# A change to a kernel

A Trainium2 kernel in raw Bass. Each change is traced through the code before it is run; then its result is given, and at the end why.

## The inputs

From the reference program:

~~~python
D_MODEL = 1024
BATCH = 1
SEQ = 512
DEPTH = 1
CHUNK = 64
Q_BLOCK = 128
EPS = 1e-6
NEG_INF = -1e30
MLA_HEADS = 8
MLA_Q_RANK = 384
MLA_KV_RANK = 256
MLA_NOPE_DIM = 64
MLA_ROPE_DIM = 32
MLA_V_DIM = 64
ROPE_BASE = 10000.0
SWA_Q_HEADS = 16
SWA_KV_HEADS = 2
SWA_GROUP = SWA_Q_HEADS // SWA_KV_HEADS
SWA_HEAD_DIM = 64
SWA_WINDOW = 128
SWA_WINDOW_CHUNKS = SWA_WINDOW // CHUNK
REL_BUCKETS = 32
REL_MAX_DIST = 128
D_FF = 2816
N_BRANCHES = 2
IN_SIZES = (MLA_Q_RANK, MLA_KV_RANK, MLA_ROPE_DIM,
            SWA_Q_HEADS * SWA_HEAD_DIM, SWA_KV_HEADS * SWA_HEAD_DIM, SWA_KV_HEADS * SWA_HEAD_DIM)
D_IN = sum(IN_SIZES)
IN_SPLIT_POINTS = tuple(int(s) for s in np.cumsum(IN_SIZES)[:-1])
MLA_OUT = MLA_HEADS * MLA_V_DIM
SWA_OUT = SWA_Q_HEADS * SWA_HEAD_DIM
kernel_name = "chunk_causal_hybrid_mla_swa_block"
_drawn_inputs = setup_inputs
def setup_inputs(seed: int = 0) -> dict:
    key = jax.random.key(seed)
    ks = jax.random.split(key, 24)
    def dense(k, fan_in, fan_out):
        return jax.random.normal(k, (DEPTH, fan_in, fan_out), jnp.float32) * fan_in ** -0.5
    def gain(k, dim):
        return 1.0 + 0.01 * jax.random.normal(k, (DEPTH, dim), jnp.float32)
    return {
        "x": jax.random.normal(ks[0], (BATCH, SEQ, D_MODEL), jnp.float32),
        "ffn1_norm": gain(ks[1], D_MODEL),
        "ffn1_w1": dense(ks[2], D_MODEL, D_FF),
        "ffn1_w3": dense(ks[3], D_MODEL, D_FF),
        "ffn1_w2": dense(ks[4], D_FF, D_MODEL),
        "mix_norm": gain(ks[5], D_MODEL),
        "w_in": dense(ks[6], D_MODEL, D_IN),
        "mla_q_norm": gain(ks[7], MLA_Q_RANK),
        "mla_w_uq": dense(ks[8], MLA_Q_RANK, MLA_HEADS * (MLA_NOPE_DIM + MLA_ROPE_DIM)),
        "mla_kv_norm": gain(ks[9], MLA_KV_RANK),
        "mla_w_ukv": dense(ks[10], MLA_KV_RANK, MLA_HEADS * (MLA_NOPE_DIM + MLA_V_DIM)),
        "rel_table": 0.5 * jax.random.normal(ks[11], (REL_BUCKETS, SWA_Q_HEADS), jnp.float32),
        "swa_sinks": 0.5 * jax.random.normal(ks[12], (DEPTH, SWA_Q_HEADS), jnp.float32),
        "w_gate": dense(ks[13], D_MODEL, N_BRANCHES * D_MODEL),
        "w_o_mla": dense(ks[14], MLA_OUT, D_MODEL),
        "w_o_swa": dense(ks[15], SWA_OUT, D_MODEL),
        "w_out": dense(ks[16], D_MODEL, D_MODEL),
        "ffn2_norm": gain(ks[17], D_MODEL),
        "ffn2_w1": dense(ks[18], D_MODEL, D_FF),
        "ffn2_w3": dense(ks[19], D_MODEL, D_FF),
        "ffn2_w2": dense(ks[20], D_FF, D_MODEL),
        "final_norm": 1.0 + 0.01 * jax.random.normal(ks[21], (D_MODEL,), jnp.float32),
    }
def setup_inputs(seed=0):
    import zlib
    import numpy as np
    out = dict(_drawn_inputs(seed))
    spreads = {}
    factors = {'ffn1_norm': 8.0,
     'mix_norm': 8.0,
     'mla_q_norm': 22.916,
     'mla_kv_norm': 25.453,
     'swa_sinks': 8.0,
     'ffn2_norm': 47.033,
     'final_norm': 30.078,
     'rel_table': 3.924}
    for name, (base, spread) in spreads.items():
        noise = np.random.default_rng([zlib.crc32(name.encode()), seed]).standard_normal(out[name].shape)
        drawn = base * np.exp(spread * noise) if base else spread * noise
        out[name] = __import__('jax').numpy.asarray(drawn.astype(out[name].dtype))
    for name, factor in factors.items():
        out[name] = (out[name] * factor).astype(out[name].dtype)
    return out
~~~

## The kernel

This version passes the check below. Parts that the changes do not touch are left out, as marked.

~~~python
import concourse.bass as bass
from concourse import mybir
from contextlib import ExitStack
import numpy as np
D, S, FF = 1024, 512, 2816
P = 128
KD = D // P
EPS = 1e-6
CHUNK = 64
NC = S // CHUNK
TT = S // P
NEG = -1e30
QR, KVR, ROPE, NOPE, VD = 384, 256, 32, 64, 64
MH = 8
SH, SKV, SD = 16, 2, 64
SG = SH // SKV
BUCKETS, MAX_DIST = 32, 128
BAND = 2 * CHUNK
NDIST = BAND + CHUNK - 1
PARTS = (8, 8, 6)
UNIT = 8 * P
LINE = 4 * S
STAGED, SPLIT = 4, 2
U_KS, U_VS, U_QS, U_FILL, U_OA, U_OB, U_OUT, U_MIX = 0, 1, 2, 10, 36, 40, 48, 56
G_QS, G_FILL, G_OA, G_OB, G_OUT, G_MIX = 2, 10, 49, 57, 65, 73
FFN_UNITS = 2 * sum(PARTS) + KD * len(PARTS)
MIX_U = MIX_G = FFN_UNITS
FFN2_U, FFN2_G = MIX_U + U_MIX, MIX_G + G_MIX
# ... lines 29 to 35 stand in the diff
FIRST = ((0, 4), (4, 8))
WARM, WARM_COLS = 5, 256
EARLY_GATES = 5
GATE_SLOTS = (2, 5, 16, 4, 0) + tuple(range(6, 16)) + (1,)
W_STEPS, M_STEPS = NC * 2, MH * TT
STEPS = W_STEPS + M_STEPS
# ... lines 42 to 79 left out
    if kind in ("latent", "gate"):
        return (kind, t) if part == 1 else None
    return (kind, part) if kind in ("sum", "kpe") else (kind, t) if kind in ("uk", "uv", "uq") else None
# ... lines 83 to 107 left out
    return MIX_G + g
def used_up(kind, t, part):
    unit = UNIT_AT.get(unit_of(kind, t))
    return unit if unit is not None and LAST_PIECE[unit][0] == (kind, t, part) else None
# ... lines 112 to 118 stand in the diff
    ALU, ACT, AX = mybir.AluOpType, mybir.ActivationFunctionType, mybir.AxisListType
    bias_rows = nc.dram_tensor("bias_rows", [SH, CHUNK, NDIST], f32)
    with ExitStack() as ctx:
        def sb(name, shape, dt=f32, scope=ctx, align=32):
            return scope.enter_context(nc.sbuf_tensor(name, shape, dt, align_bytes=align))
        def sem(name):
            return ctx.enter_context(nc.semaphore(name))
        var, rstd, corr, minus_half = (sb(n, [P, TT]) for n in ("var", "rstd", "corr", "minus_half"))
        gain = sb("gain", [P, 4 * KD + 5, 1])
# ... lines 128 to 131 left out
        idn = sb("idn", [P, P])
        one = sb("one", [P, P])
# ... lines 134 to 138 left out
        staged = sb("staged", [P, STAGED, UNIT])
        rms = sb("rms", [P, S])
        acc = sb("acc", [P, 2, S])
        sq = sb("sq", [P, 2, S])
        root_sq = sb("root_sq", [P, S])
        lat_root = acc[:, 0, :]
        rope_sb = sb("rope_sb", [P, S])
        bias = sb("bias", [P, SG // 2, SKV, BAND])
        with ExitStack() as ffn:
            h_hi = sb("h_hi", [P, max(PARTS), S], f32r, ffn, align=LINE)
            h_lo = sb("h_lo", [P, max(PARTS), S], f32r, ffn, align=LINE)
            a_rms = sb("a_rms", [P, 2, S], f32, ffn)
            silu = sb("silu", [P, 2, S], f32, ffn)
            hid = sb("hid", [P, 2, S], f32, ffn)
            hot = sb("hot", [BUCKETS, NDIST], f32, ffn)
            rel = sb("rel", [BUCKETS, SH], f32, ffn)
            rel_rows = sb("rel_rows", [SH, NDIST], f32, ffn)
# ... lines 156 to 162 stand in the diff
            lat_half = sb("lat_half", [P, S], f32, r)
            lat_hi = sb("lat_hi", [P, 5, S], f32r, r, align=LINE)
            lat_lo = sb("lat_lo", [P, 5, S], f32r, r, align=LINE)
        with ExitStack() as r:
# ... lines 167 to 183 left out
        bank = [ctx.enter_context(nc.psum_tensor(f"bank{b}", [P, S], f32)) for b in range(8)]
        O_BANK, S_BANK, T_BANK, RMS_BANK = 2, 4, 6, 6
# ... lines 186 to 191 left out
        def group_bank(n):
            return bank[(n + (BANK_TURN if n >= MIX_G + G_OA else 0)) % 4]
        staged_in = [sem(f"staged_in{n}") for n in range(STAGED)]
        hi_done, lo_done = sem("hi_done"), sem("lo_done")
        grp_ready = sem("grp_ready")
        grp_read = sem("grp_read")
        x_in = [sem(f"x_in{n}") for n in range(KD)]
        gain_in, const_in, rel_in, half_ready, table_in = (
            sem("gain_in"), sem("const_in"), sem("rel_in"), sem("half_ready"), sem("table_in"))
        first_in = [sem(f"first_in{n}") for n in range(2)]
        first_hi, first_lo, zero_made, early_in = sem("first_hi"), sem("first_lo"), sem("zero_made"), sem("early_in")
        xg_hi_done, xg_ready = sem("xg_hi_done"), sem("xg_ready")
        sq_done, acc_done, acc_clear = sem("sq_done"), sem("acc_done"), sem("acc_clear")
        ss_ready, root_ready = sem("ss_ready"), sem("root_ready")
        lat_log, lat_rooted, lat_step, lat_scaled = sem("lat_log"), sem("lat_rooted"), sem("lat_step"), sem("lat_scaled")
        q_hi_done, q_ready, rstd_step, q_scaled = sem("q_hi_done"), sem("q_ready"), sem("rstd_step"), sem("q_scaled")
        x_log, x_root, x_root_step, rms_ready = sem("x_log"), sem("x_root"), sem("x_root_step"), sem("rms_ready")
        tanh_done, silu_step, h_hi_done, h_ready = sem("tanh_done"), sem("silu_step"), sem("h_hi_done"), sem("h_ready")
        rel_banked, rel_copied, rows_out, bias_in = sem("rel_banked"), sem("rel_copied"), sem("rows_out"), sem("bias_in")
        lat_hi_done, lat_ready = sem("lat_hi_done"), sem("lat_ready")
        kpe_step, kpe_ready, kpe_spread, ks_clear = sem("kpe_step"), sem("kpe_ready"), sem("kpe_spread"), sem("ks_clear")
        rope_in, q_spread = sem("rope_in"), [sem(f"q_spread{n}") for n in range(MH // 2)]
        kpe_weights = sem("kpe_weights")
        vband_banked, vband_ready = sem("vband_banked"), sem("vband_ready")
        sink_turned = sem("sink_turned")
        s_ready, s_step, max_ready, exp_done = sem("s_ready"), sem("s_step"), sem("max_ready"), sem("exp_done")
        den_step, swa_rden = sem("den_step"), sem("swa_rden")
        swa_probs, mla_probs = sem("swa_probs"), sem("mla_probs")
        t_ready, t_read, pv_done, o_read = sem("t_ready"), sem("t_read"), sem("pv_done"), sem("o_read")
        swa_hi_done, swa_ready = sem("swa_hi_done"), sem("swa_ready")
        om_hi_done, om_ready = sem("om_hi_done"), sem("om_ready")
        gate_tanh = sem("gate_tanh")
        sum_made, sum_hi_done, sum_ready = sem("sum_made"), sem("sum_hi_done"), sem("sum_ready")
        end_hi_done, end_lo_done = sem("end_hi_done"), sem("end_lo_done")
# ... lines 226 to 231 stand in the diff
        sq_base = [sum(NORM_TILES[:n]) for n in range(6)]
        norm_width = (D, D, KVR, QR, D)
        summed_at = {NORM_X1: (ss_ready, 1), NORM_MIX: (ss_ready, 2), NORM_KV: (grp_ready, MIX_G + GROUP_AT["sum", "kv"] + 1),
                     NORM_Q: (grp_ready, MIX_G + GROUP_AT["sum", "q"] + 1), NORM_X2: (ss_ready, 3)}
        X_NORMS = (NORM_X1, NORM_MIX, NORM_X2)
        LATENT_NORMS = (NORM_KV, NORM_Q)
        EPS_PART = EPS * D / P
# ... lines 239 to 247 stand in the diff
            for i in range(first):
                body(i)
            if n - last - first == 1:
                body(first)
            elif n - last > first:
                with eng.Fori(first, n - last) as i:
# ... lines 254 to 259 left out
        def half_cols(half):
            return slice(half * HALF, (half + 1) * HALF)
        def norm_rows(t):
            return slice(t * P, (t + 1) * P)
        def query_keys(i):
            return (i + 1) * P
        def m_step(n):
# ... lines 267 to 272 stand in the diff
            return slice(FIRST[n][0] * P, FIRST[n][1] * P)
        def first_split(u, n):
            return slice(u * UNIT + FIRST[n][0] * P, u * UNIT + FIRST[n][1] * P)
        def first_load(eng, u, n):
            signal = staged_in[u] if n == 1 else first_in[u]
            rows = slice(n * P // 2, (n + 1) * P // 2)
            src = (ffn1_w1, ffn1_w3)[u][0][rows, :].rearrange("a (b c) -> (a b) c", b=2)
            eng.dma_start(staged[:, u, first_cols(n)], src).then_inc(signal, 16)
        block = ctx.enter_context(nc.Block())
        @block.sync
        def _(sp):
            def load(src, u, i=0):
                wait_past(sp, lo_done, u - STAGED + 1 + 4 * i)
                cols = int(np.prod(src.shape[1:]))
                sp.dma_start(staged[:, u % STAGED, 0:cols], src).then_inc(staged_in[u % STAGED], 16)
# ... lines 288 to 330 left out
            sp.wait_ge(rows_out, 16)
            for half in range(2):
                for pair in range(SG // 2):
                    src = bass.AP(bias_rows, (2 * pair + half) * CHUNK * NDIST + CHUNK - 1,
                                  [[NDIST - 1, CHUNK], [SG * CHUNK * NDIST, SKV], [1, BAND]])
                    sp.dma_start(bias[half * CHUNK:(half + 1) * CHUNK, pair], src).then_inc(bias_in, 16)
# ... lines 337 to 345 left out
            def spread_query(n):
                sp.wait_ge(grp_read, MIX_G + GROUP_AT["uq", Q_ROPE[n]] + 1)
# ... lines 348 to 353 left out
            for (kind, t), w in UNIT_AT.items():
                if w == UNIT_AT["uk", 0]:
                    sp.wait_ge(lat_step, 3)
                    sp.dma_start(root_sq[:, :], rope_2).then_inc(rope_in, 16)
                elif w == UNIT_AT["gate", 3]:
                    sp.wait_ge(kpe_ready, 1)
                    sp.dma_start(km[NOPE:P, 1:MH, :], km[NOPE:P, 0:1, :].to_broadcast([P - NOPE, MH - 1, S]))\
                        .then_inc(kpe_spread, 16)
                elif w == UNIT_AT["uq", 1]:
                    spread_query(0)
# ... lines 364 to 377 stand in the diff
                if n >= 2:
                    pool.wait_ge(*summed_at[n - 2])
                if n == NORM_X2:
                    pool.wait_ge(lat_scaled, 1)
                pool.memset(acc[:, n % 2, :], EPS_PART if n in X_NORMS else 0.0).then_inc(acc_clear, 1)
            def add_square(n, t, i=0):
# ... lines 384 to 387 left out
                pool.tensor_tensor(acc[:, n % 2, :], acc[:, n % 2, :], sq[:, s % 2, :], ALU.add)\
                    .then_inc(acc_done, 1)
            def root(n):
                pool.wait_ge(grp_read, summed_at[n][1])
                pool.wait_ge(half_ready, 1)
# ... lines 393 to 399 stand in the diff
                            pool.wait_ge(h_hi_done, fb + j + 1 + 2 * i)
                            pool.tensor_tensor(h_lo[:, 2 * i + j, :], hid[:, (fb + j) % 2, :],
                                               h_hi[:, 2 * i + j, :].bitcast(f32), ALU.subtract)\
                                .then_inc(h_ready, 1)
# ... lines 404 to 425 left out
            def normalise(n):
                alone(swa_probs, n + 1)
                pool.wait_ge(swa_rden, n + 1)
                tiles = probs[:, n % 2, :].rearrange("p (t k) -> p t k", t=4)
                pool.tensor_tensor(tiles, tiles, rden[:, n % 2, :].unsqueeze(2).to_broadcast([P, 4, P]), ALU.mult)\
                    .then_inc(swa_probs, 1)
            def filler(kind, t, part):
                rope_rows = slice(NOPE, P)
                if kind == "latent" and part == 1:
                    n, first = (NORM_KV, 0) if t < 2 else (NORM_Q, 2)
# ... lines 436 to 454 left out
            def summed_lo(i):
                for j in range(4):
                    pool.wait_ge(sum_hi_done, j + 1 + 4 * i)
                    pool.tensor_tensor(sum_at(4 * i + j, 1), gsum[:, j % 2, :],
                                       sum_at(4 * i + j, 0).bitcast(f32), ALU.subtract).then_inc(sum_ready, 1)
            loop(pool, 2, summed_lo, first=1)
# ... lines 461 to 476 stand in the diff
            act.wait_ge(half_ready, 1)
            nc.scalar.activation(corr[:, :], minus_half[:, :], ACT.Copy).then_inc(table_in, 1)
            def split_hi(u, i=0):
                if isinstance(i, int) and u + 4 * i >= LAST_U:
                    end_split(u + 4 * i - LAST_U)
                    return
                act.wait_ge(staged_in[u % STAGED], 16 * (u // STAGED + 1) + 16 * i)
                if not (isinstance(i, int) and u + 4 * i < 2 * SPLIT):
                    act.wait_ge(grp_ready, groups_by(u - SPLIT) + 4 * i)
                nc.scalar.activation(w_hi[:, u % SPLIT, :], staged[:, u % STAGED, :], ACT.Copy).then_inc(hi_done, 1)
            def square(n, src, t, i=0):
                s = sq_base[n] + t
                nc.scalar.activation(sq[:, s % 2, :], src, ACT.Square).then_inc(sq_done, 1)
            def square_free(n, t, i=0):
                wait_past(act, acc_done, sq_base[n] + t - 1 + 4 * i)
            def scale_hi(layer, t, i=0):
                k = 4 * i + t
                nc.scalar.activation(xg_hi[:, k, :], x[:, k, :], ACT.Copy,
                                     scale=gain[:, layer * KD + k, :]).then_inc(xg_hi_done, 1)
            def up_tile(u, g, f, j, i):
                split_hi(u + SPLIT, i)
                act.wait_ge(grp_read, g + 1 + 4 * i)
                nc.scalar.activation(silu[:, j, :], a_rms[:, j, :], ACT.Tanh, scale=0.5).then_inc(tanh_done, 1)
                split_hi(u + 1 + SPLIT, i)
                act.wait_ge(grp_read, g + 2 + 4 * i)
                nc.scalar.activation(h_hi[:, 2 * i + j, :], hid[:, j, :], ACT.Copy).then_inc(h_hi_done, 1)
# ... lines 503 to 509 stand in the diff
                    split_hi(u + j + SPLIT, i)
                    if n is None:
                        continue
# ... lines 513 to 517 left out
            def x_norm_root(n, ahead=()):
# ... lines 519 to 521 left out
                act.wait_ge(ss_ready, X_NORMS.index(n) + 1)
                nc.scalar.activation(rms[:, :], bank[RMS_BANK][:, :], ACT.Ln, scale=1.0 / D).then_inc(x_log, 1)
                act.wait_ge(x_log, X_NORMS.index(n) + 1)
                nc.scalar.activation(rms[:, :], rms[:, :], ACT.Exp, scale=-0.5).then_inc(x_root, 1)
            def ffn_program(u, g, fb, of, n, layer):
                for p, nf in enumerate(PARTS):
# ... lines 528 to 530 left out
                    if p == 0:
# ... lines 532 to 535 left out
                        for j in range(2):
# ... lines 537 to 542 left out
                            nc.scalar.activation(h_hi[:, j, :], hid[:, j, :], ACT.Copy).then_inc(h_hi_done, 1)
# ... lines 544 to 550 left out
                    end = p == len(PARTS) - 1
# ... lines 552 to 578 left out
            def exponentials(n):
# ... lines 580 to 583 left out
                if n < W_STEPS:
                    nc.scalar.activation(sinkd[:, n % 2, :], sinkd[:, n % 2, :], ACT.Exp)
                    for t in range(4):
                        e = nc.scalar.activation(probs[:, n % 2, t * P:(t + 1) * P], b[:, t * P:(t + 1) * P], ACT.Exp,
                                                 bias=nmax[:, n % 2, t:t + 1], accum_out=den[:, n % 2, t:t + 1])
                    e.then_inc(exp_done, 1)
                else:
                    i = m_step(n)[1]
                    keys = query_keys(i)
                    nc.scalar.activation(probs[:, n % 2, 0:keys], b[:, 0:keys], ACT.Exp, bias=nmax[:, n % 2, 0:1],
                                         scale=q_scale[:, i:i + 1], accum_out=den[:, n % 2, 0:1]).then_inc(exp_done, 1)
# ... lines 595 to 617 left out
            def filler(kind, t, part):
                if kind == "latent" and part == 1:
                    n, first = (NORM_KV, 0) if t < 2 else (NORM_Q, 2)
# ... lines 621 to 698 left out
            def swa_hi(k):
                act.wait_ge(grp_ready, g + G_OA)
                nc.scalar.activation(xg_hi[:, k, :].rearrange("p (c q) -> p c q", c=NC), qs[:, k // 2, :, k % 2, :],
                                     ACT.Copy).then_inc(swa_hi_done, 1)
# ... lines 703 to 706 left out
            def ob_tiles(i):
                for j in range(4):
                    split_hi(u + U_OB + j + SPLIT, i)
                    act.wait_ge(sum_made, j + 1 + 4 * i)
                    nc.scalar.activation(sum_at(4 * i + j, 0), gsum[:, j % 2, :], ACT.Copy).then_inc(sum_hi_done, 1)
            loop(act, 2, ob_tiles, first=1)
            loop(act, 2, lambda i: down_tiles(u + U_OUT, g + G_OUT, NORM_X2, 2, i))
            ffn_program(FFN2_U, FFN2_G, sum(PARTS), NORM_X2, None, None)
# ... lines 715 to 750 stand in the diff
                    return
                dve.wait_ge(hi_done, u + 1 + 4 * i)
                nc.vector.tensor_tensor(w_lo[:, u % SPLIT, :], staged[:, u % STAGED, :],
                                        w_hi[:, u % SPLIT, :].bitcast(f32), ALU.subtract).then_inc(lo_done, 1)
# ... lines 755 to 765 left out
            def query_scales():
# ... lines 767 to 780 left out
                nc.vector.tensor_scalar(q_minus[:, :], rstd[:, :], -M_SCALE, None, ALU.mult).then_inc(q_scaled, 1)
                dve.wait_ge(q_scaled, 1)
            def newton(r, sums, half_squared, step, done, signal):
                nc.vector.tensor_tensor(half_squared, r, r, ALU.mult).then_inc(step, 1)
                dve.wait_ge(step, 2 * done + 1)
                nc.vector.scalar_tensor_tensor(out=half_squared, in0=sums, scalar=-0.5 / D, in1=half_squared,
                                               op0=ALU.mult, op1=ALU.mult).then_inc(step, 1)
                dve.wait_ge(step, 2 * done + 2)
                nc.vector.scalar_tensor_tensor(out=r, in0=half_squared, scalar=1.5, in1=r, op0=ALU.add, op1=ALU.mult)\
                    .then_inc(signal, 1)
                dve.wait_ge(signal, done + 1)
# ... lines 792 to 824 left out
            def ffn_program(u, g, fb, layer, n, bring=None):
                for p, nf in enumerate(PARTS):
# ... lines 827 to 854 left out
                    end = p == len(PARTS) - 1
# ... lines 856 to 905 left out
            def scores(n):
# ... lines 907 to 914 left out
                if n < W_STEPS:
                    c, kv = n // 2, n % 2
                    tiles = b[:, :].rearrange("p (t k) -> p t k", t=4)
# ... lines 918 to 1080 left out
            for d in range(KD):
                dve.wait_ge(swa_hi_done, d + 1)
                nc.vector.tensor_tensor(xg_lo[:, d, :].rearrange("p (c q) -> p c q", c=NC), qs[:, d // 2, :, d % 2, :],
                                        xg_hi[:, d, :].bitcast(f32).rearrange("p (c q) -> p c q", c=NC),
                                        ALU.subtract).then_inc(swa_ready, 1)
# ... lines 1086 to 1092 left out
            def ob_tiles(i):
                for j in range(4):
# ... lines 1095 to 1103 left out
                    nc.vector.tensor_tensor(gsum[:, j % 2, :], gate_at(2 * k), gate_at(2 * k + 1), ALU.add)\
                        .then_inc(sum_made, 1)
            loop(dve, 2, ob_tiles, first=1)
            loop(dve, 2, lambda i: down_tiles(u + U_OUT, g + G_OUT, 0.5, 2, i))
# ... lines 1108 to 1137 stand in the diff
                wh, wl = w_hi[:, u % SPLIT, w_cols], w_lo[:, u % SPLIT, w_cols]
                nc.tensor.matmul(o, wh, hi, start=start, stop=False)
                nc.tensor.matmul(o, wh, lo, start=False, stop=False)
                return nc.tensor.matmul(o, wl, hi, start=False, stop=stop)
            def unit_ready(u, i=0):
                pe.wait_ge(lo_done, u + 1 + 4 * i)
# ... lines 1144 to 1146 left out
            def product(u, g, src, nk, i=0, arrive=None):
                unit_ready(u, i)
                o = bank_free(g, i)[:, :]
                for k in range(nk):
                    if arrive:
                        pe.wait_ge(arrive[0], arrive[1] + k + 1)
                    last = three(o, slice(k * P, (k + 1) * P), u, *src(k), k == 0, k == nk - 1)
                last.then_inc(grp_ready, 1)
            def pair_product(u, g, src, nk, i=0, arrive=None):
                for half in range(2):
                    for j in range(2):
# ... lines 1158 to 1160 left out
                        for k in range(half * nk // 2, (half + 1) * nk // 2):
                            if arrive and j == 0:
                                pe.wait_ge(arrive[0], arrive[1] + k + 1)
                            last = three(group_bank(g + j)[:, :], slice(k * P, (k + 1) * P), u + j, *src(k),
                                         k == 0, k == nk - 1)
                        if half == 1:
                            last.then_inc(grp_ready, 1)
# ... lines 1168 to 1178 left out
            def sum_squares(n, b, signal):
                pe.wait_ge(acc_done, sq_base[n + 1])
                for t in range(TT):
                    last = nc.tensor.matmul(b[:, t:t + 1], acc[:, n % 2, norm_rows(t)], one[:, 0:1],
# ... lines 1183 to 1217 left out
            def first_pair():
                for pair in range(KD // 2):
                    for j in range(2):
# ... lines 1221 to 1229 left out
                        for k in (2 * pair, 2 * pair + 1):
# ... lines 1231 to 1238 left out
                            last = nc.tensor.matmul(bank[j][:, :], first_wlo[:, cols], xg_hi[:, k, :],
# ... lines 1240 to 1247 left out
            def band_scores(c):
# ... lines 1249 to 1254 left out
                for pair in range(SG // 2):
                    for kv in range(SKV):
                        rows = slice(kv * SD, (kv + 1) * SD)
                        last = nc.tensor.matmul(bank[S_BANK + kv][:, pair * BAND:(pair + 1) * BAND],
# ... lines 1259 to 1274 left out
            for w in range(U_QS, U_FILL):
                product(u + w, g + w, from_x, KD)
                if w == 3:
                    pe.wait_ge(grp_read, g + U_VS + 1)
                    pe.wait_ge(rel_copied, 1)
                    for c in range(NC):
                        last = nc.tensor.transpose(bank[S_BANK + c // 4][:, (c % 4) * P:(c % 4 + 1) * P],
                                                   vs_t[:, c * CHUNK:c * CHUNK + BAND], idn[:, :])
                    last.then_inc(vband_banked, 1)
            def transposes(n):
# ... lines 1285 to 1291 left out
                for t in range(4 if n < W_STEPS else m_step(n)[1] + 1):
                    last = nc.tensor.transpose(b[:, t * P:(t + 1) * P], probs[:, n % 2, t * P:(t + 1) * P], idn[:, :])
# ... lines 1294 to 1322 left out
            def half_product(uu, r, half):
# ... lines 1324 to 1326 left out
                for k in range(4 * half, 4 * half + 4):
                    last = three(filler_bank(r)[:, :], slice(k * P, (k + 1) * P), uu, *from_x(k), k == 0, k == KD - 1)
                if half == 1:
                    last.then_inc(grp_ready, 1)
            def filler(kind, t, part):
# ... lines 1332 to 1334 left out
                elif kind == "kpe" and part == 0:
                    o = next_bank(gg)
                    pe.wait_ge(kpe_weights, 1)
                    for turn in range(2):
                        for c in range(P // ROPE):
                            k = 2 * c + turn
                            last = nc.tensor.matmul(o[c * ROPE:(c + 1) * ROPE, :], rot[:, k * ROPE:(k + 1) * ROPE],
# ... lines 1342 to 1352 left out
                elif kind == "uk":
# ... lines 1354 to 1357 left out
                    for k in range(2):
                        last = three(o, slice((2 * t + k) * P, (2 * t + k + 1) * P), uu, *latent(k),
                                     k == 0, k == 1)
                    last.then_inc(grp_ready, 1)
                elif kind == "uv":
# ... lines 1363 to 1365 left out
                    for k in range(2):
# ... lines 1367 to 1370 left out
                        last = nc.tensor.matmul(o, cl, vh, start=False, stop=k == 1)
                    last.then_inc(grp_ready, 1)
                elif kind == "uq":
# ... lines 1374 to 1377 left out
                    for k in range(3):
                        tile = t % 2 * 3 + k
                        last = three(o, slice(tile * P, (tile + 1) * P), uu, *latent(2 + k),
# ... lines 1381 to 1402 left out
            for d in range(KD):
# ... lines 1404 to 1408 left out
                for k in range(4):
                    tile = d % 2 * 4 + k
                    last = three(o, slice(tile * P, (tile + 1) * P), uu, om[:, 0, k, :], om[:, 1, k, :], k == 0, k == 3)
                last.then_inc(grp_ready, 1)
# ... lines 1413 to 1419 left out
                pair_product(u + U_OUT, g + G_OUT, from_sum, KD, i, arrive=(sum_ready, 0))
                for j in (2, 3):
                    product(u + U_OUT + j, g + G_OUT + j, from_sum, KD, i)
# ... lines 1423 to 1465 stand in the diff
    n = BAND - 1 - np.arange(NDIST)
    a = np.abs(n)
    large = exact + (np.log(np.maximum(a, 1).astype(np.float32) / np.float32(exact))
                     / np.float32(np.log(MAX_DIST / exact)) * np.float32(half - exact)).astype(np.int32)
    return np.where(n < 0, half, 0) + np.where(a < exact, a, np.minimum(large, half - 1))
def constants():
    onehot = (np.arange(BUCKETS)[:, None] == buckets()[None, :]).astype(np.float32)
# ... lines 1473 to 1479 left out
    half = np.eye(ROPE, dtype=np.float32)
    other = np.roll(half, ROPE // 2, axis=1)
    turn = np.tile(np.concatenate([-other, half, half, other], axis=1), (P // ROPE, 1))
    return dict(ident=np.eye(P, dtype=np.float32), ones=np.ones((P, P), np.float32), turn=turn, onehot=onehot,
                rope=rope, rope_2=rope_2, mask=mask)
def lay_out(a):
    def tiles(w):
# ... lines 1487 to 1490 left out
    w_in, w_uq, w_ukv = a["w_in"][0], a["mla_w_uq"][0], a["mla_w_ukv"][0]
# ... lines 1492 to 1506 left out
    uk = tiles(ukv[:, :, :NOPE].reshape(KVR, MH * NOPE))
    uv = ukv[:, :, NOPE:].reshape(2, P, MH * VD).transpose(1, 0, 2)
    gate = tiles(a["w_gate"][0]).reshape(2, KD, P, D).transpose(1, 0, 2, 3)
    oa = tiles(a["w_o_mla"][0]).reshape(4, 2, P, 4 * P).transpose(0, 2, 1, 3)
    ob = a["w_o_swa"][0].reshape(SH, SD, D)[heads].reshape(SH * SD, D)
    gains = np.concatenate([columns(a[k].reshape(-1)) for k in
# ... lines 1513 to 1519 stand in the diff
    for w in ("w1", "w3"):
        first = out[f"ffn1_{w}"].copy()
        first[0] = first[0].reshape(P, 2, UNIT // 2).transpose(1, 0, 2).reshape(P, UNIT)
        out[f"ffn1_{w}"] = first
    out.update(w_in=tiles(big), w_kpe=kpe.reshape(KD, P, ROPE).transpose(1, 0, 2).reshape(P, -1),
               w_uk=uk.transpose(1, 0, 2).reshape(P, -1), w_uv=uv.reshape(P, -1), w_uq=uq.reshape(3, P, 6 * P),
# ... lines 1526 to 1529 left out
def kernel(**inputs):
    import concourse.bacc as bacc
    from concourse.bass_utils import run_bass_kernel_spmd
    nc = bacc.Bacc("TRN2", target_bir_lowering=False, num_devices=1)
    arrays, args = {}, {}
    for name, a in lay_out({k: np.asarray(v) for k, v in inputs.items()}).items():
# ... lines 1536 to 1543 stand in the diff
~~~

## The check

Each version is built for the chip and then run in the instruction-level simulator with its race detector on. The run must end, and the outputs must be finite and agree with the reference within bounds. A version can fail by a data race, a semaphore race, a deadlock, NaN or inf, wrong values, a read of memory that it has not written, or a refusal by the build. The simulator fills memory that was never written with NaN and refuses most reads of bytes that still belong to an earlier tile.

## Change 1, to the kernel above

~~~diff
--- before.py
+++ after.py
@@ -29,7 +29,8 @@
 UNITS = FFN2_U + FFN_UNITS
 LAST_F = PARTS[-1]
 LAST_U, LAST_G = UNITS - KD, FFN2_G + FFN_UNITS - KD
-HALVES, HALF = 2, S // 2
+HALF = S // 2
+ROW_TILES, ROW_COLS = HALF // P, D // 2
 BANK_TURN = (2 - MIX_G - G_OA) % 4
 Q_ROPE, Q_NOPE = (0, 3), (1, 2, 4, 5)
 AHEAD = 4
@@ -112,7 +113,7 @@
 UNIT_AT, GROUP_AT, LAST_PIECE = numbers()
 SPLIT_IN_SLOT = {UNIT_AT[kind, t] for slot in fillers() for what, t, kind in slot if what == "split"}
 BY_ACT = {GROUP_AT[kind, t] for kind, t in GROUP_AT if kind in ("uk", "uv") or kind == "uq" and t in Q_NOPE}
-def trunk_layer(nc, x_t, gains, ffn1_w1, ffn1_w3, ffn1_w2, ffn2_w1, ffn2_w3, ffn2_w2, w_in, w_kpe, w_uk,
+def trunk_layer(nc, x_t, gains, final_row, ffn1_w1, ffn1_w3, ffn1_w2, ffn2_w1, ffn2_w3, ffn2_w2, w_in, w_kpe, w_uk,
                 w_uv, w_uq, w_gate, w_oa, w_ob, w_out, rel_table, sinks, ident, ones, turn, onehot, rope,
                 rope_2, mask, out):
     f32, f32r = mybir.dt.float32, mybir.dt.float32r
@@ -156,7 +157,10 @@
             end_hi = sb("end_hi", [P, KD, LAST_F * P], f32r, ffn, align=LINE)
             end_lo = sb("end_lo", [P, KD, LAST_F * P], f32r, ffn, align=LINE)
             sq_end = sb("sq_end", [P, 2, HALF], f32, ffn)
-            acc_end = sb("acc_end", [P, HALVES, HALF], f32, ffn)
+            acc_end = sb("acc_end", [P, HALF], f32, ffn)
+            tok_sq, tok_part, tok_var, tok_log, tok_root, tok_half, tok_rstd = (
+                sb(n, [P, 2 * ROW_TILES], f32, ffn) for n in
+                ("tok_sq", "tok_part", "tok_var", "tok_log", "tok_root", "tok_half", "tok_rstd"))
         mix = ctx
         with ExitStack() as r:
             lat = sb("lat", [P, 5, S], f32, r)
@@ -226,6 +230,10 @@
         end_ready, end_read, end_sq, end_acc, end_clear = (
             sem("end_ready"), sem("end_read"), sem("end_sq"), sem("end_acc"), sem("end_clear"))
         end_summed, end_root, end_step, end_rms = sem("end_summed"), sem("end_root"), sem("end_step"), sem("end_rms")
+        row_in, row_ready, row_sq, row_gained = sem("row_in"), sem("row_ready"), sem("row_sq"), sem("row_gained")
+        row_part, row_var, row_log, row_root = sem("row_part"), sem("row_var"), sem("row_log"), sem("row_root")
+        row_step, row_rstd = sem("row_step"), sem("row_rstd")
+        row_made, row_scaled = sem("row_made"), sem("row_scaled")
         out_scaled, out_made, out_sent = sem("out_scaled"), sem("out_made"), sem("out_sent")
         NORM_TILES = (KD, KD, KVR // P, QR // P, KD)
         NORM_X1, NORM_MIX, NORM_KV, NORM_Q, NORM_X2 = range(5)
@@ -239,9 +247,8 @@
         LOG_EXP = "natural_log_exp_and_others"
         LATENT = {"kv": (NORM_KV, (0, 1)), "q": (NORM_Q, (2, 3, 4))}
         PLAN = fillers()
-        END_SUM = (6, 4)
-        OUT_0 = {4: (0, 1, 2), 5: (3, 4, 5), 6: (6, 7)}
-        SENT = ((0, 0, 3), (0, 3, 6), (0, 6, 8)), ((1, 0, 3), (1, 5, 7)), ((1, 3, 5), (1, 7, 8))
+        END_SUM = 6
+        SENT = (0, 3), (3, 6), (6, 8)
         M_SCALE = float(NOPE + ROPE) ** -0.5
         FFNS = ((0, 0, 0, ffn1_w1, ffn1_w3, ffn1_w2), (FFN2_U, FFN2_G, sum(PARTS), ffn2_w1, ffn2_w3, ffn2_w2))
         def loop(eng, n, body, first=0, last=0):
@@ -267,6 +274,14 @@
             m = n - W_STEPS
             return m // (2 * TT) * 2 + m % 2, m // 2 % TT
         PAIR_END = {W_STEPS + 2 * TT * (pair + 1) - 1: pair for pair in range(MH // 2)}
+        out_cols = out[0].rearrange("(k p c) -> k p c", k=KD, p=P)
+        out_rows = out[1].rearrange("(t p d) -> t p d", t=ROW_TILES, p=P)
+        y_rows = [v[:, :, :].rearrange("p a b -> p (a b)") for v in (a_rms, silu)]
+        gain_row = bias[:, :, :, :].rearrange("p a b c -> p (a b c)")
+        def row_cols(d):
+            return slice(d * ROW_COLS, (d + 1) * ROW_COLS)
+        def row_tokens(j):
+            return slice(HALF + j * P, HALF + (j + 1) * P)
         first_whi, first_wlo = (v[:, :, :].rearrange("p a b -> p (a b)") for v in (end_hi, end_lo))
         first_sq = [v[:, n, :] for v in (sq, a_rms, silu, hid) for n in range(2)]
         def first_cols(n):
@@ -364,14 +379,20 @@
                 elif w == UNIT_AT["uq", 1] + STAGED:
                     spread_query(1)
                 load(sources[kind][t], u + w)
+            sp.wait_ge(max_ready, W_STEPS)
+            sp.dma_start(gain_row, final_row.to_broadcast([P, D])).then_inc(row_in, 16)
             loop(sp, 1, tiles_of(w_oa, U_OA))
             loop(sp, 2, tiles_of(w_ob, U_OB))
             loop(sp, 2, tiles_of(w_out, U_OUT))
             ffn_loads(FFN2_U, ffn2_w1, ffn2_w3, ffn2_w2)
-            for half, first, end in SENT[0] + SENT[1]:
-                sp.wait_ge(out_made, KD * half + end)
-                sp.dma_start(out[half, first:end].rearrange("k p c -> p k c"), x[:, first:end, half_cols(half)]).then_inc(out_sent, 16)
-            sp.wait_ge(out_sent, 16 * sum(len(s) for s in SENT))
+            for first, end in SENT:
+                sp.wait_ge(out_made, end)
+                sp.dma_start(out_cols[first:end].rearrange("k p c -> p k c"), x[:, first:end, 0:HALF])\
+                    .then_inc(out_sent, 16)
+            for j in range(ROW_TILES):
+                sp.wait_ge(row_made, j + 1)
+                sp.dma_start(out_rows[j, :, row_cols(0)], y_rows[j][:, row_cols(0)]).then_inc(out_sent, 16)
+            sp.wait_ge(out_sent, 16 * (len(SENT) + 2 * ROW_TILES))
         @block.gpsimd
         def _(pool):
             def clear_acc(n):
@@ -393,7 +414,7 @@
                 pool.tensor_tensor(rstd[:, :], var[:, :], minus_half[:, :], ALU.pow).then_inc(root_ready, 1)
             def ffn_program(fb, n, bring=None):
                 if n is None:
-                    pool.memset(acc_end[:, :, :], EPS_PART).then_inc(end_clear, 1)
+                    pool.memset(acc_end[:, :], EPS_PART).then_inc(end_clear, 1)
                 for p, nf in enumerate(PARTS):
                     def hidden_lo(i):
                         for j in range(2):
@@ -461,16 +482,12 @@
             clear_acc(NORM_X2)
             loop(pool, 2, lambda i: [add_square(NORM_X2, t, i) for t in range(4)], first=1)
             ffn_program(sum(PARTS), None)
-            def add_end(half, tiles):
-                pool.wait_ge(end_clear, 1)
-                for k in tiles:
-                    pool.wait_ge(end_sq, KD * half + k + 1)
-                    if k:
-                        pool.wait_ge(end_acc, KD * half + k)
-                    pool.tensor_tensor(acc_end[:, half, :], acc_end[:, half, :], sq_end[:, k % 2, :], ALU.add)\
-                        .then_inc(end_acc, 1)
-            add_end(0, range(KD))
-            add_end(1, range(KD - 1))
+            pool.wait_ge(end_clear, 1)
+            for k in range(KD):
+                pool.wait_ge(end_sq, k + 1)
+                if k:
+                    pool.wait_ge(end_acc, k)
+                pool.tensor_tensor(acc_end[:, :], acc_end[:, :], sq_end[:, k % 2, :], ALU.add).then_inc(end_acc, 1)
         @block.scalar
         def _(act):
             act.dma_start(gain[:, :, 0], gains).then_inc(gain_in, 16)
@@ -503,7 +520,7 @@
             def end_split(k):
                 u = LAST_U + k
                 act.wait_ge(staged_in[u % STAGED], 16 * (u // STAGED + 1))
-                nc.scalar.activation(end_hi[:, k, :], staged[:, u % STAGED, 0:LAST_F * P], ACT.Copy)\
+                nc.scalar.activation(end_hi[:, k, :], staged[:, u % STAGED, 0:LAST_F * P], ACT.Copy, scale=0.25)\
                     .then_inc(end_hi_done, 1)
             def down_tiles(u, g, n, layer, i):
                 for j in range(4):
@@ -715,36 +732,45 @@
             for k in range(SPLIT, AHEAD):
                 end_split(k)
             nc.scalar.preload_act_table_set(LOG_EXP)
-            def root_end(half):
-                r = rms[:, half_cols(half)]
-                act.wait_ge(end_summed, half + 1)
-                nc.scalar.activation(r, bank[END_SUM[half]][:, 0:HALF], ACT.Ln, scale=1.0 / D)\
-                    .then_inc(x_log, 1)
-                act.wait_ge(x_log, len(X_NORMS) + half + 1)
-                nc.scalar.activation(r, r, ACT.Exp, scale=-0.5).then_inc(end_root, 1)
-            for half in range(HALVES):
-                for k in range(KD):
-                    if half == 0 and k + AHEAD < KD:
-                        end_split(k + AHEAD)
-                    n = KD * half + k
-                    act.wait_ge(end_read, n + 1)
-                    if half or k >= 2:
-                        act.wait_ge(end_acc, KD * half + k - 1)
-                    nc.scalar.activation(sq_end[:, k % 2, :], x[:, k, half_cols(half)], ACT.Square).then_inc(end_sq, 1)
-                    nc.scalar.activation(x[:, k, half_cols(half)], x[:, k, half_cols(half)], ACT.Copy,
-                                         scale=gain[:, 3 * KD + k, :]).then_inc(out_scaled, 1)
-                    if half == 1 and k == 2:
-                        root_end(0)
-            root_end(1)
-            for half, first, end in SENT[2]:
-                act.wait_ge(out_made, KD * half + end)
-                act.dma_start(out[half, first:end].rearrange("k p c -> p k c"), x[:, first:end, half_cols(half)]).then_inc(out_sent, 16)
+            for k in range(KD):
+                if k + AHEAD < KD:
+                    end_split(k + AHEAD)
+                act.wait_ge(end_read, k + 1)
+                if k >= 2:
+                    act.wait_ge(end_acc, k - 1)
+                nc.scalar.activation(sq_end[:, k % 2, :], x[:, k, 0:HALF], ACT.Square).then_inc(end_sq, 1)
+                nc.scalar.activation(x[:, k, 0:HALF], x[:, k, 0:HALF], ACT.Copy, scale=gain[:, 3 * KD + k, :])\
+                    .then_inc(out_scaled, 1)
+            def root_end():
+                act.wait_ge(end_summed, 1)
+                nc.scalar.activation(rms[:, 0:HALF], bank[END_SUM][:, 0:HALF], ACT.Ln, scale=1.0 / D).then_inc(x_log, 1)
+                act.wait_ge(x_log, len(X_NORMS) + 1)
+                nc.scalar.activation(rms[:, 0:HALF], rms[:, 0:HALF], ACT.Exp, scale=-0.5).then_inc(end_root, 1)
+            for j in range(ROW_TILES):
+                for d in range(2):
+                    q = 2 * j + d
+                    act.wait_ge(row_ready, q + 1)
+                    nc.scalar.activation(sq[:, d, :], group_bank(LAST_G + KD + q)[:, :], ACT.Square,
+                                         accum_out=tok_sq[:, q:q + 1]).then_inc(row_sq, 1)
+                    if q == 0:
+                        root_end()
+                act.wait_ge(row_var, j + 1)
+                nc.scalar.activation(tok_log[:, j:j + 1], tok_var[:, j:j + 1], ACT.Ln).then_inc(row_log, 1)
+                act.wait_ge(row_log, j + 1)
+                nc.scalar.activation(tok_root[:, j:j + 1], tok_log[:, j:j + 1], ACT.Exp, scale=-0.5).then_inc(row_root, 1)
+                act.wait_ge(row_gained, 2 * j + 2)
+                act.wait_ge(row_rstd, j + 1)
+                nc.scalar.activation(y_rows[j][:, row_cols(1)], y_rows[j][:, row_cols(1)], ACT.Copy,
+                                     scale=tok_rstd[:, j:j + 1]).then_inc(row_scaled, 1)
+                act.wait_ge(row_scaled, j + 1)
+                act.dma_start(out_rows[j, :, row_cols(1)], y_rows[j][:, row_cols(1)]).then_inc(out_sent, 16)
         @block.vector
         def _(dve):
             def end_split(k):
                 dve.wait_ge(end_hi_done, k + 1)
-                nc.vector.tensor_tensor(end_lo[:, k, :], staged[:, (LAST_U + k) % STAGED, 0:LAST_F * P],
-                                        end_hi[:, k, :].bitcast(f32), ALU.subtract).then_inc(lo_done, 1)
+                nc.vector.scalar_tensor_tensor(out=end_lo[:, k, :], in0=staged[:, (LAST_U + k) % STAGED, 0:LAST_F * P],
+                                               scalar=0.25, in1=end_hi[:, k, :].bitcast(f32),
+                                               op0=ALU.mult, op1=ALU.subtract).then_inc(lo_done, 1)
             def split_lo(u, i=0):
                 if isinstance(i, int) and u + 4 * i >= LAST_U:
                     end_split(u + 4 * i - LAST_U)
@@ -1108,30 +1134,54 @@
             ffn_program(FFN2_U, FFN2_G, sum(PARTS), None, NORM_X2)
             for k in range(SPLIT, AHEAD):
                 end_split(k)
-            def make_rms_end(half):
-                dve.wait_ge(end_root, half + 1)
-                newton(rms[:, half_cols(half)], bank[END_SUM[half]][:, 0:HALF],
-                       root_sq[:, half_cols(half)], end_step, half, end_rms)
-            def make_out(half, tiles):
-                dve.wait_ge(out_scaled, KD * half + tiles[-1] + 1)
-                for k in tiles:
-                    nc.vector.tensor_tensor(x[:, k, half_cols(half)], x[:, k, half_cols(half)], rms[:, half_cols(half)],
-                                            ALU.mult).then_inc(out_made, 1)
-            for half in range(HALVES):
+            for k in range(KD):
+                if k + AHEAD < KD:
+                    end_split(k + AHEAD)
+                dve.wait_ge(end_ready, k + 1)
+                nc.vector.tensor_tensor(x[:, k, 0:HALF], group_bank(LAST_G + k)[:, 0:HALF], x[:, k, 0:HALF], ALU.add)\
+                    .then_inc(end_read, 1)
+            def finish_columns():
+                dve.wait_ge(end_root, 1)
+                newton(rms[:, 0:HALF], bank[END_SUM][:, 0:HALF], root_sq[:, 0:HALF], end_step, 0, end_rms)
+                dve.wait_ge(out_scaled, KD)
                 for k in range(KD):
-                    if half == 0 and k + AHEAD < KD:
-                        end_split(k + AHEAD)
-                    n = KD * half + k
-                    dve.wait_ge(end_ready, n + 1)
-                    nc.vector.scalar_tensor_tensor(out=x[:, k, half_cols(half)], in0=group_bank(LAST_G + n)[:, 0:HALF],
-                                                   scalar=0.25, in1=x[:, k, half_cols(half)],
-                                                   op0=ALU.mult, op1=ALU.add).then_inc(end_read, 1)
-                    if half == 1 and k == 3:
-                        make_rms_end(0)
-                    if half == 1 and k in OUT_0:
-                        make_out(0, OUT_0[k])
-            make_rms_end(1)
-            make_out(1, range(KD))
+                    nc.vector.tensor_tensor(x[:, k, 0:HALF], x[:, k, 0:HALF], rms[:, 0:HALF], ALU.mult)\
+                        .then_inc(out_made, 1)
+            def token_root(j):
+                one_col = slice(j, j + 1)
+                dve.wait_ge(row_sq, 2 * j + 2)
+                dve.wait_ge(row_part, j + 1)
+                nc.vector.scalar_tensor_tensor(out=tok_var[:, one_col], in0=tok_sq[:, 2 * j + 1:2 * j + 2],
+                                               scalar=1.0 / D, in1=tok_part[:, one_col], op0=ALU.mult, op1=ALU.add)\
+                    .then_inc(row_var, 1)
+                dve.wait_ge(row_root, j + 1)
+                nc.vector.tensor_tensor(tok_half[:, one_col], tok_root[:, one_col], tok_root[:, one_col], ALU.mult)\
+                    .then_inc(row_step, 1)
+                dve.wait_ge(row_step, 2 * j + 1)
+                nc.vector.scalar_tensor_tensor(out=tok_half[:, one_col], in0=tok_half[:, one_col], scalar=-0.5,
+                                               in1=tok_var[:, one_col], op0=ALU.mult, op1=ALU.mult)\
+                    .then_inc(row_step, 1)
+                dve.wait_ge(row_step, 2 * j + 2)
+                nc.vector.scalar_tensor_tensor(out=tok_rstd[:, one_col], in0=tok_half[:, one_col], scalar=1.5,
+                                               in1=tok_root[:, one_col], op0=ALU.add, op1=ALU.mult)\
+                    .then_inc(row_rstd, 1)
+                dve.wait_ge(row_rstd, j + 1)
+            dve.wait_ge(row_in, 16)
+            for j in range(ROW_TILES):
+                for d in range(2):
+                    q = 2 * j + d
+                    dve.wait_ge(row_ready, q + 1)
+                    nc.vector.tensor_tensor(y_rows[j][:, row_cols(d)], group_bank(LAST_G + KD + q)[:, :],
+                                            gain_row[:, row_cols(d)], ALU.mult).then_inc(row_gained, 1)
+                    if q == 0:
+                        finish_columns()
+                    if d == 0:
+                        dve.wait_ge(row_sq, q + 1)
+                        nc.vector.tensor_scalar(tok_part[:, j:j + 1], tok_sq[:, q:q + 1], 1.0 / D, EPS,
+                                                ALU.mult, ALU.add).then_inc(row_part, 1)
+                token_root(j)
+                nc.vector.tensor_scalar(y_rows[j][:, row_cols(0)], y_rows[j][:, row_cols(0)], tok_rstd[:, j:j + 1],
+                                        None, ALU.mult).then_inc(row_made, 1)
         @block.tensor
         def _(pe):
             def three(o, w_cols, u, hi, lo, start, stop):
@@ -1423,43 +1473,53 @@
             loop(pe, 2, ob_tiles)
             loop(pe, 2, out_tiles)
             ffn_program(FFN2_U, FFN2_G, sum(PARTS), 2, NORM_X2)
-            def end_product(half, k, tiles=range(LAST_F)):
-                n = KD * half + k
-                o = group_bank(LAST_G + n)[:, 0:HALF]
+            def end_product(k, tiles=range(LAST_F)):
+                o = group_bank(LAST_G + k)[:, 0:HALF]
                 if tiles[0] == 0:
                     pe.wait_ge(lo_done, LAST_U + k + 1)
-                    if n < 4:
-                        pe.wait_ge(grp_read, LAST_G - 3 + n)
+                    if k < 4:
+                        pe.wait_ge(grp_read, LAST_G - 3 + k)
                     else:
-                        pe.wait_ge(end_read, n - 3)
+                        pe.wait_ge(end_read, k - 3)
                 for f in tiles:
-                    if n == 0:
+                    if k == 0:
                         pe.wait_ge(h_ready, 2 * sum(PARTS) - LAST_F + f + 1)
                     w_cols = slice(f * P, (f + 1) * P)
-                    hi, lo = h_hi[:, f, half_cols(half)], h_lo[:, f, half_cols(half)]
+                    hi, lo = h_hi[:, f, 0:HALF], h_lo[:, f, 0:HALF]
                     nc.tensor.matmul(o, end_hi[:, k, w_cols], hi, start=f == 0, stop=False)
                     nc.tensor.matmul(o, end_hi[:, k, w_cols], lo, start=False, stop=False)
                     last = nc.tensor.matmul(o, end_lo[:, k, w_cols], hi, start=False, stop=f == LAST_F - 1)
                 if tiles[-1] == LAST_F - 1:
                     last.then_inc(end_ready, 1)
-            def sum_end(half):
-                o, last = bank[END_SUM[half]][:, 0:HALF], KD * (half + 1) - half
-                pe.wait_ge(end_acc, last)
-                acc_sum = nc.tensor.matmul(o, one[:, :], acc_end[:, half, :], start=True, stop=half == 0)
-                if half == 1:
-                    pe.wait_ge(end_sq, KD * HALVES)
-                    acc_sum = nc.tensor.matmul(o, one[:, :], sq_end[:, (KD - 1) % 2, :], start=False, stop=True)
-                acc_sum.then_inc(end_summed, 1)
+            def row_product(j, d):
+                q = 2 * j + d
+                o = group_bank(LAST_G + KD + q)
+                pe.wait_ge(end_read, KD + q - 3)
+                for c in range(4):
+                    nc.tensor.matmul(o[:, c * P:(c + 1) * P], x[:, 4 * d + c, row_tokens(j)], idn[:, :],
+                                     start=c == 0, stop=False, is_transpose=True)
+                y = o[:, :].rearrange("p (k c) -> p k c", k=4)
+                for f in range(LAST_F):
+                    hi, lo = h_hi[:, f, row_tokens(j)], h_lo[:, f, row_tokens(j)]
+                    wh, wl = (w[:, 4 * d:4 * d + 4, f * P:(f + 1) * P] for w in (end_hi, end_lo))
+                    nc.tensor.matmul(y, hi, wh, start=False, stop=False)
+                    nc.tensor.matmul(y, hi, wl, start=False, stop=False)
+                    last = nc.tensor.matmul(y, lo, wh, start=False, stop=f == LAST_F - 1)
+                last.then_inc(row_ready, 1)
             for k in range(2):
-                end_product(0, k, range(LAST_F - 1))
+                end_product(k, range(LAST_F - 1))
             for k in range(2):
-                end_product(0, k, range(LAST_F - 1, LAST_F))
-            for half in range(HALVES):
-                for k in range(2 if half == 0 else 0, KD):
-                    end_product(half, k)
-                    if half == 1 and k == 1:
-                        sum_end(0)
-            sum_end(1)
+                end_product(k, range(LAST_F - 1, LAST_F))
+            for k in range(2, KD):
+                end_product(k)
+            pe.wait_ge(grp_read, LAST_G - 2 * LAST_F)
+            row_product(0, 0)
+            pe.wait_ge(end_acc, KD)
+            nc.tensor.matmul(bank[END_SUM][:, 0:HALF], one[:, :], acc_end[:, :], start=True, stop=True)\
+                .then_inc(end_summed, 1)
+            row_product(0, 1)
+            for d in range(2):
+                row_product(1, d)
 def buckets():
     half = BUCKETS // 2
     exact = half // 2
@@ -1513,7 +1573,7 @@
                             ("ffn1_norm", "mix_norm", "ffn2_norm", "final_norm", "mla_kv_norm", "mla_q_norm")], axis=1)
     head = np.arange(SH).reshape(SKV, SG // 2, 2).transpose(2, 0, 1)
     sinks = np.repeat(a["swa_sinks"][0][head], CHUNK, axis=0)
-    out = dict(x_t=a["x"][0].T.reshape(KD, P, S), gains=gains)
+    out = dict(x_t=a["x"][0].T.reshape(KD, P, S), gains=gains, final_row=a["final_norm"].reshape(1, D))
     for n in (1, 2):
         for w in ("w1", "w3", "w2"):
             out[f"ffn{n}_{w}"] = tiles(a[f"ffn{n}_{w}"][0])
@@ -1536,8 +1596,8 @@
         a = np.ascontiguousarray(a)
         arrays[f"in_{name}"] = a
         args[name] = nc.dram_tensor(f"in_{name}", a.shape, mybir.dt.from_np(a.dtype), kind="ExternalInput").ap()
-    args["out"] = nc.dram_tensor("out", (2, KD, P, S // 2), mybir.dt.float32, kind="ExternalOutput").ap()
+    args["out"] = nc.dram_tensor("out", (2, S * D // 2), mybir.dt.float32, kind="ExternalOutput").ap()
     trunk_layer(nc, **args)
     r = run_bass_kernel_spmd(nc, [arrays], core_ids=[0])
     y = r.results[0]["out"]
-    return np.ascontiguousarray(y.transpose(0, 3, 1, 2).reshape(S, D))[None]
+    return np.concatenate([y[0].reshape(D, S // 2).T, y[1].reshape(S // 2, D)])[None]
~~~

### Trace

1. The diff, hunk by hunk:
- Constants: `HALVES` goes; `ROW_TILES = 2`, `ROW_COLS = 512`.
- Signature and `lay_out`: `final_row`, shape (1, 1024).
- SBUF: `acc_end` shrinks to [P, 256]; seven `tok_*` tiles [P, 4] are added.
- Twelve `row_*` semaphores; `END_SUM = 6`; `SENT` has three entries.
- Views: `out_cols`, `out_rows`, `y_rows` over `a_rms` and `silu`, `gain_row` over `bias`.
- SP: DMA into `bias` after `max_ready`, new output DMAs.
- Pool: one accumulation of 8 squares.
- ACT: `end_split` with scale 0.25, column half, then row tiles with `tok_*`.
- DVE: matching `end_split`, columns, rows.
- PE: `end_product(k)` on columns 0:256, `row_product(j, d)` for tokens 256..511.
- Output (2, 262144) and the host concatenation.

2. Scale. The old read was `0.25 * bank + x`. Now `end_hi` = round(0.25·w) and `end_lo = 0.25·staged - end_hi`, with a plain add for columns. Both weight parts carry 0.25, and rows use the same parts. The products agree with the old ones.

3. Row product shapes. The transpose has stationary `x[:, 4d+c, tokens]` and moving `idn`, giving token rows by 128 model columns at `o[:, c*P:(c+1)*P]`. Then `h_hi[:, f, tokens]` is stationary and `end_hi[:, 4d:4d+4, f*P:(f+1)*P]` is moving, 4×128 = 512 columns, one bank. For d=1, c=3 the model tile is 7, which matches weight tile 7. Terms hi·hi, hi·lo and lo·hi are all present.

4. Do the matmuls add to the transposed x? c=0 has `start=True`, which clears the bank's written-bits; c=1..3 find clear bits in their own columns and overwrite. The Trainium skill's PSUM page says that an fp32 transpose sets the bit on its outputs (only 1- or 2-byte ones do not), so the following `start=False` matmuls accumulate. x is fp32, so the residual survives.

5. Is x complete for tokens 256..511? The down groups of part 1 end at LAST_G-13, since the last part has 12 up groups. `pe.wait_ge(grp_read, LAST_G - 2 * LAST_F)` covers groups 0..LAST_G-13. PE had already waited for `grp_read` LAST_G at k=3. DVE's last adds write only `0:HALF`, disjoint from the transposes' columns.

6. Bank reuse. Row q uses the bank of column group 4+q. The wait is `end_read >= 5+q`: q=0 needs 5 (k=0..4), q=3 needs 8. No bank is used again by a later row. Column k=4 waits `end_read` 1 and k=7 waits 4, as four rotating banks require. Bank 6 is written once after `end_acc` 8, read by ACT's `Ln`, and by `newton` after `end_root`.

7. ACT and DVE on one row bank. Both wait `row_ready >= q+1`; ACT then runs `Square` on `group_bank(LAST_G + KD + q)` and DVE multiplies from the same bank. Nothing orders the two reads, and their spans overlap. They change no bytes, so no ordinary data race exists. The Trainium skill's PSUM page, however, counts ScalarE-read with VectorE-read on one bank × quadrant as a collision on silicon. The printed text does not settle whether the simulator's detector treats two reads so. This stays open as the main risk.

8. Deadlock around q=0. PE issues row (0,0), waits `end_acc` 8, sums, then does row (0,1). ACT finishes all eight column squares before rows; Pool needs only `end_sq` and its own `end_clear` and `end_acc`. After `row_ready` 1, ACT squares and enters `root_end`, awaiting `end_summed`. DVE multiplies, enters `finish_columns`, awaiting `end_root` and `out_scaled` 8. No wait points back to a later item, so the chain ends.

9. Row statistics, j=0. `tok_part = sq0/D + EPS` after `row_sq` 1; `tok_var = sq1/D + tok_part` after `row_sq` 2 and `row_part` 1. ACT waits `row_var` 1, does Ln, waits `row_log` 1, does Exp(-0.5). DVE waits `row_root` 1, squares, multiplies by -0.5·var, then `(half+1.5)*root`, with `row_step` 1 and 2. For j=1 the waits are `row_sq` 4 and `row_step` 3 and 4. The formula is a correct Newton step.

10. Overwrites. `sq[:, 0, :]` is rewritten at q=2; ACT has passed `row_var` 1, which followed `row_sq` 2, so q=0 and q=1 completed. Pool's old reads of `sq` ended before the NORM_X2 sum that ACT waited for in `ss_ready`. `a_rms` and `silu` are overwritten only after `row_ready`; PE had waited for all of `h_ready`, which needs every `hid`, built from both.

11. DVE scales `y_rows[j]` columns 0:512 without waiting on `row_gained`. Is its own write finished? The write is followed by `row_part`, the token chain and the wait `row_rstd >= j+1` on a later DVE instruction. The PSUM page calls VectorE's queue strict FIFO, so the increment of that later DVE instruction also covers the earlier write. ACT scales columns 512:1024 after `row_gained` 2j+2 and `row_rstd` j+1, then waits `row_scaled` before its DMA.

12. `gain_row` occupies 4·2·128 = 1024 columns of `bias`. SP waits `max_ready` 16, all window steps. The lines between the bias read and that increment are left out; a maximum taken over biased scores comes after the read. The loads behind the wait are `w_oa` onward, which window steps do not need. DVE waits `row_in` 16 before the first use.

13. Output. `out_sent` totals 3 + 2 + 2 = 7 DMAs, 112, equal to `16 * (3 + 4)`. `out_made` gives 3, 6, 8. `y[0].reshape(1024, 256).T` and `y[1].reshape(256, 1024)` join to 512 rows.

14. Space and rules. `acc_end` saves 1024 B per partition while seven small tiles add about 224 B. Semaphores total roughly 115 of the 256 on the core, of which some are reserved. Each DVE instruction has at most one PSUM tensor input, Pool touches SBUF only, and each matmul fills at most one bank. `tok_*` tiles are all written before being read.

15. Weighing. Arithmetic, counters, bank reuse and buffer lifetimes all close. The riskiest new access is the transpose seed under accumulating matmuls, closed by `start=c == 0` and by the fp32 written-bit rule. The unresolved point is the paired ACT/DVE read of a row bank; if the detector counts reads against reads, the failure would be B. The forecast is a pass, with that reservation.

Verdict before the run: it passes the check (chance of passing: 66 in 100).

### Result

The version failed with a data race.

~~~text
PsumBankConflict: PSUM bank conflict (core 0): Activation READ(bank2) and the earlier DVE READ(bank2) both use PSUM bank 2, partitions 0-31, and nothing orders them: the earlier instruction is DVE instruction #822 and engine Activation is only synchronized with DVE instructions through #821.
Prior Instruction I-4854 : DVE TensorTensor wait:S[row_ready]>=1 out=[dt.float32@a_rms_set:[[1024, 128], [1, 512]]] in=[dt.float32@bank2_set:[[512, 128], [1, 512]], dt.float32@bias_set:[[1024, 128], [1, 512]]] op=AluOpType.mult  update:S[row_gained]++1
Current Instruction I-2826 : ACT Activation wait:S[row_ready]>=1 out=[dt.float32@sq_set:[[1024, 128], [1, 512]], dt.float32@tok_sq_set:[[4, 128], [1, 1]]] in=[dt.float32@bank2_set:[[512, 128], [1, 512]], 0, 1, 0] func=ActivationFunctionType.Square  update:S[row_sq]++1
~~~

## Trying a fix

Step 7 found this: the DVE multiply of `row_ready >= 1`, instruction #822, and ACT's `Square` both read bank 2; ACT is synchronized with DVE only through #821. ACT must wait for `row_gained`; the reverse would deadlock, since ACT enters `root_end` while DVE waits.

~~~diff
--- before.py
+++ after.py
@@ -751,4 +751,5 @@
                     q = 2 * j + d
                     act.wait_ge(row_ready, q + 1)
+                    act.wait_ge(row_gained, q + 1)
                     nc.scalar.activation(sq[:, d, :], group_bank(LAST_G + KD + q)[:, :], ACT.Square,
                                          accum_out=tok_sq[:, q:q + 1]).then_inc(row_sq, 1)
~~~

`row_gained` q+1 is raised by the multiply itself, so all four row banks are read by DVE first and ACT second. DVE's multiply of q needs only squares of earlier rows and `end_root`, which ACT issues before its next square, so no cycle forms. Bank 6 is already ordered by `end_root`. The remaining risk is a value fault in the transposed residual under the accumulating matmuls, hidden until now by the conflict. Chance of passing: 83 in 100.

The patched version passed the check.

The pass confirms that the missing wait was the fault, and the transposed residual gives values within bounds; the patched version was not run on a chip. The patch cures it, giving up the overlap of the two reads. `act.wait_ge(row_gained, 2 * j + 2)` is now redundant.

"the reverse would deadlock" is false: `.then_inc(row_sq, 1)` precedes `root_end()`. "needs only" is false too: q = 2 also follows `token_root(0)`, which waits for `row_root`. ACT raises that before its square of q = 2, so still no cycle forms.

## Why change 1 failed

The Trainium skill's PSUM page gives the rule: two engines may not use one bank and quadrant at once, reads against reads included. Before the change DVE alone read each end product's bank, and ACT squared `x` in SBUF after `end_read`.

A chip would be harmed too where the two reads overlap in time: that page measured overlapping ScalarE and VectorE reads raising `PSUM_COLLISION` in 20 of 20 executes, with mostly wrong data read.

The trace in hindsight. Step 7 found the exact pair and cited the right page, but left it open. It wrote "They change no bytes, so no ordinary data race exists" and "The printed text does not settle whether the simulator's detector treats two reads so". The check fails a version by a data race, and the page counts reads against reads as a collision. That the detector might be more lenient than the chip had no ground.

Step 15 then ranked the transpose seed as "The riskiest new access" above a pair that nothing orders, and forecast a pass. Step 6 did order two readers of one bank, ACT's `Ln` and `newton` on bank 6 through `end_root`. For the row banks step 7 found that no such wait exists, and the forecast did not act on it. The recounts of `end_read` in step 6, `grp_read` in step 5 and `out_sent` in step 13 hold.

To carry over. When a change gives one PSUM bank and quadrant two readers on different engines, look for a wait, or a chain of waits, that puts one reader after the other. A shared wait on the producer orders neither, and two reads count as a conflict.
